# A change to a kernel

A Trainium2 kernel in Tile. Each change is traced through the code before it is run; then its result is given, and at the end why.

## The inputs

From the reference program:

~~~python
D_MODEL = 1024
BATCH = 1
SEQ = 256
DEPTH = 2
D_CONV = D_MODEL
CONV_GROUPS = 8
SHORT_CONV_K = 3
D_RNN = D_MODEL
RNN_HEADS = 4
RNN_HEAD_DIM = D_RNN // RNN_HEADS
RNN_CONV_K = 4
LRU_C = 8.0
N_BRANCH = 2
D_FF = 2816
D_IN = 3 * D_CONV + 2 * D_RNN + N_BRANCH * D_MODEL
SPLITS = (D_CONV, 2 * D_CONV, 3 * D_CONV, 3 * D_CONV + D_RNN, 3 * D_CONV + 2 * D_RNN)
ALPHA = (2.0 * DEPTH) ** 0.25
BETA = (8.0 * DEPTH) ** -0.25
LN_EPS = 1e-5
kernel_name = "hybrid_shortconv_rglru_macaron_deepnorm"
_drawn_inputs = setup_inputs
def setup_inputs(seed: int = 0) -> dict:
    key = jax.random.key(seed)
    ks = jax.random.split(key, 20)
    f32 = jnp.float32
    nrm = lambda k, shape, scale: jax.random.normal(k, shape, f32) * scale
    x = jax.random.normal(ks[0], (BATCH, SEQ, D_MODEL), f32)
    w_in = nrm(ks[1], (DEPTH, D_MODEL, D_IN), D_MODEL ** -0.5)
    b_merge = nrm(ks[2], (DEPTH, N_BRANCH * D_MODEL), 0.1)
    sc_w = nrm(ks[3], (DEPTH, SHORT_CONV_K, D_CONV), SHORT_CONV_K ** -0.5)
    rc_w = nrm(ks[4], (DEPTH, RNN_CONV_K, D_RNN), RNN_CONV_K ** -0.5)
    rc_b = nrm(ks[5], (DEPTH, D_RNN), 0.02)
    rg_w = nrm(ks[6], (DEPTH, 2, RNN_HEADS, RNN_HEAD_DIM, RNN_HEAD_DIM), RNN_HEAD_DIM ** -0.5)
    rg_b = nrm(ks[7], (DEPTH, 2, D_RNN), 0.1)
    u = jax.random.uniform(ks[8], (DEPTH, D_RNN), f32, 0.9, 0.999)
    s_a = u ** (1.0 / LRU_C)
    a_param = jnp.log(s_a) - jnp.log1p(-s_a)
    w_out_conv = nrm(ks[9], (DEPTH, D_CONV, D_MODEL), D_CONV ** -0.5)
    w_out_rnn = nrm(ks[10], (DEPTH, D_RNN, D_MODEL), D_RNN ** -0.5)
    w_o = nrm(ks[11], (DEPTH, D_MODEL, D_MODEL), BETA * D_MODEL ** -0.5)
    ffn_w1 = nrm(ks[12], (DEPTH, 2, D_MODEL, 2 * D_FF), D_MODEL ** -0.5)
    ffn_w2 = nrm(ks[13], (DEPTH, 2, D_FF, D_MODEL), BETA * D_FF ** -0.5)
    ln_g = 1.0 + nrm(ks[14], (DEPTH, 3, D_MODEL), 0.02)
    ln_b = nrm(ks[15], (DEPTH, 3, D_MODEL), 0.02)
    return {"x": x, "w_in": w_in, "b_merge": b_merge, "sc_w": sc_w, "rc_w": rc_w,
            "rc_b": rc_b, "rg_w": rg_w, "rg_b": rg_b, "a_param": a_param,
            "w_out_conv": w_out_conv, "w_out_rnn": w_out_rnn, "w_o": w_o,
            "ffn_w1": ffn_w1, "ffn_w2": ffn_w2, "ln_g": ln_g, "ln_b": ln_b}
def setup_inputs(seed=0):
    import zlib
    import numpy as np
    out = dict(_drawn_inputs(seed))
    spreads = {}
    factors = {'b_merge': 5.035, 'rc_b': 3.927, 'rg_b': 8.0}
    for name, (base, spread) in spreads.items():
        noise = np.random.default_rng([zlib.crc32(name.encode()), seed]).standard_normal(out[name].shape)
        drawn = base * np.exp(spread * noise) if base else spread * noise
        out[name] = __import__('jax').numpy.asarray(drawn.astype(out[name].dtype))
    for name, factor in factors.items():
        out[name] = (out[name] * factor).astype(out[name].dtype)
    return out
~~~

## The kernel

This version passes the check below.

~~~python
import math
from contextlib import ExitStack
import concourse.bass as bass
import concourse.tile as tile
from concourse import mybir
from concourse.masks import make_identity
from concourse._compat import with_exitstack
F32 = mybir.dt.float32
F32R = mybir.dt.float32r
AF = mybir.ActivationFunctionType
ALU = mybir.AluOpType
P = 128
NBUF = 6
NRAW = 4
NSLOT = 22
LAG = 3
LOOK = 6
NFILL = 2
MIX = [
    (t.rstrip("0123"), int(t[-1]) if t[-1].isdigit() else 0)
    for t in (
        "x0 c0 x1 v0 x2 b0 rg0 x3 c1 rg1 v1 rg2 b1 rg3 sqrt c2 v2 b2 c3 v3 b3 lru0 gb0 lru1 "
        "wc0 wc1 wc2 lru2 wc3 ga0 ga1 lru3 ga2 ga3 y0 y1 y2 y3 gb1 gb2 gb3 wr0 wr1 wr2 wr3"
    ).split()
]
class Unit:
    def __init__(self, srcs, shape):
        self.srcs, self.shape = srcs, shape
@with_exitstack
def trunk_kernel(
    ctx: ExitStack,
    tc: tile.TileContext,
    x: bass.AP,
    w_in: bass.AP,
    b_merge: bass.AP,
    sc_w: bass.AP,
    rc_w: bass.AP,
    rc_b: bass.AP,
    rg_w: bass.AP,
    rg_b: bass.AP,
    a_param: bass.AP,
    w_out_conv: bass.AP,
    w_out_rnn: bass.AP,
    w_o: bass.AP,
    ffn_w1: bass.AP,
    ffn_w2: bass.AP,
    ln_g: bass.AP,
    ln_b: bass.AP,
    out: bass.AP,
):
    nc = tc.nc
    _, S, D = x.shape
    DEPTH = w_in.shape[0]
    DFF = ffn_w2.shape[2]
    NT = S // P
    KD = D // P
    KF = DFF // P
    NPF = KF // 2
    ALPHA = (2.0 * DEPTH) ** 0.25
    EPS = 1e-5
    GC = math.sqrt(2.0 / math.pi)
    NPAIR = KD // 2
    const = ctx.enter_context(tc.tile_pool(name="const", bufs=1))
    praw = ctx.enter_context(tc.tile_pool(name="praw", bufs=NRAW))
    phi = ctx.enter_context(tc.tile_pool(name="phi", bufs=NBUF))
    plo = ctx.enter_context(tc.tile_pool(name="plo", bufs=NBUF))
    act = ctx.enter_context(tc.tile_pool(name="act", bufs=NSLOT))
    small = ctx.enter_context(tc.tile_pool(name="small", bufs=4))
    pw = ctx.enter_context(tc.tile_pool(name="pw", bufs=8, space=bass.MemoryType.PSUM))
    def slot(name, dt=F32):
        return act.tile([P, 2, S], dt, tag="s", name=name)
    def bank(name):
        return pw.tile([P, 512], F32, tag="w", name=name)
    def f(ap):
        return ap.bitcast(F32)
    ident = const.tile([P, P], F32, name="ident")
    xtok = const.tile([P, NT, D], F32, name="xtok")
    xh = const.tile([P, KD, S], F32R, name="xh")
    xl = const.tile([P, KD, S], F32R, name="xl")
    gB = const.tile([P, D], F32, name="gB")
    bB = const.tile([P, D], F32, name="bB")
    NV = 13 * KD
    O_BM, O_SC, O_RC, O_RB, O_RG, O_A = 0, 2 * KD, 5 * KD, 9 * KD, 10 * KD, 12 * KD
    vec = const.tile([P, DEPTH, NV], F32, name="vec")
    hbm = const.tile([P, DEPTH, 2 * KD], F32, name="hbm")
    hrg = const.tile([P, DEPTH, 2 * KD], F32, name="hrg")
    sp2 = const.tile([P, DEPTH, KD], F32, name="sp2")
    tiny = const.tile([P, 1], F32, name="tiny")
    mhalf = const.tile([P, 1], F32, name="mhalf")
    def load_x(hh):
        for t in range(NT):
            cols = slice(hh * 512, (hh + 1) * 512)
            nc.sync.dma_start(out=xtok[:, t, cols], in_=x[0, t * P : (t + 1) * P, cols])
    rows = []
    def load_vectors():
        for l in range(DEPTH):
            r = const.tile([NV, P], F32, name=f"rows{l}")
            for src, o, n in (
                (b_merge[l], O_BM, 2 * KD),
                (sc_w[l].rearrange("k d -> (k d)"), O_SC, 3 * KD),
                (rc_w[l].rearrange("k d -> (k d)"), O_RC, 4 * KD),
                (rc_b[l], O_RB, KD),
                (rg_b[l].rearrange("k d -> (k d)"), O_RG, 2 * KD),
                (a_param[l], O_A, KD),
            ):
                nc.sync.dma_start(out=r[o : o + n, :], in_=src.rearrange("(r p) -> r p", p=P))
            rows.append(r)
    def vectors_pe():
        ps = bank("vps")
        for l in range(DEPTH):
            nc.tensor.transpose(ps[:, l * NV : (l + 1) * NV], rows[l], ident[:NV, :NV])
        nc.scalar.copy(vec.rearrange("p l v -> p (l v)"), ps[:, : DEPTH * NV])
    def vectors_post():
        nc.vector.tensor_scalar_mul(hbm, vec[:, :, O_BM : O_BM + 2 * KD], 0.5)
        nc.vector.tensor_scalar_mul(hrg, vec[:, :, O_RG : O_RG + 2 * KD], 0.5)
        a = vec[:, :, O_A : O_A + KD]
        shp = [P, DEPTH, KD]
        t = {n: const.tile(shp, F32, name=f"sp_{n}") for n in ("na", "e", "base", "d", "q", "acc")}
        nc.vector.scalar_tensor_tensor(t["na"], a, -1.0, a, op0=ALU.mult, op1=ALU.min)
        nc.gpsimd.memset(t["base"], math.e)
        nc.gpsimd.tensor_tensor(t["e"], t["base"], t["na"], op=ALU.pow)
        nc.vector.tensor_scalar_add(t["d"], t["e"], 2.0)
        nc.vector.reciprocal(t["d"], t["d"])
        nc.vector.tensor_mul(t["d"], t["d"], t["e"])
        nc.vector.tensor_mul(t["q"], t["d"], t["d"])
        nc.vector.tensor_scalar_mul(t["acc"], t["q"], 1.0 / 19)
        for n in (17, 15, 13, 11, 9, 7, 5, 3):
            nc.vector.scalar_tensor_tensor(
                t["acc"], t["acc"], 1.0 / n, t["q"], op0=ALU.add, op1=ALU.mult
            )
        nc.vector.scalar_tensor_tensor(t["acc"], t["acc"], 1.0, t["d"], op0=ALU.add, op1=ALU.mult)
        nc.vector.tensor_scalar(t["na"], a, -1.0, 0.0, op0=ALU.mult, op1=ALU.max)
        nc.vector.scalar_tensor_tensor(
            t["na"], t["acc"], 2.0, t["na"], op0=ALU.mult, op1=ALU.add
        )
        nc.vector.tensor_scalar_mul(sp2, t["na"], 2.0)
    units = []
    def unit(srcs, shape):
        units.append(Unit(srcs, shape))
        return units[-1]
    def unit_a(w, c0):
        return unit([(0, w[:, c0 : c0 + 256].rearrange("(k p) c -> p k c", p=P))], (KD, 256))
    def unit_b(w, q):
        return unit([(0, w[q * 256 : (q + 1) * 256, :].rearrange("(k p) c -> p k c", p=P))], (2, D))
    def unit_half(parts, h):
        n = 512 // len(parts)
        srcs = []
        for i, (w, c0) in enumerate(parts):
            s = w[h * 512 : (h + 1) * 512, c0 : c0 + n].rearrange("(k p) c -> p k c", p=P)
            srcs.append((i * n, s))
        return unit(srcs, (4, 512))
    def emit_unit(u, parts=1, first=False):
        raw = praw.tile([P, 2048], F32, tag="raw", name="raw")
        hi = phi.tile([P, 2048], F32R, tag="hi", name="hi")
        lo = plo.tile([P, 2048], F32R, tag="lo", name="lo")
        view = lambda t: t.rearrange("p (a b) -> p a b", b=u.shape[-1])
        n, m = u.shape[0] // parts, 2048 // parts
        for i in range(parts):
            for c0, src in u.srcs:
                nc.sync.dma_start(
                    out=view(raw)[:, i * n : (i + 1) * n, c0 : c0 + src.shape[-1]], in_=src[:, i * n : (i + 1) * n, :]
                )
            part = slice(i * m, (i + 1) * m)
            (nc.vector.tensor_copy if first else nc.scalar.copy)(hi[:, part], raw[:, part])
            nc.vector.tensor_sub(lo[:, part], raw[:, part], f(hi[:, part]))
        u.h, u.l = view(hi), view(lo)
    def mm(ps, lhs, rhs, first, last):
        nc.tensor.matmul(ps, lhs, rhs, start=first, stop=last)
    def mm_cols(ps, u, c, xs, first=True, last=True):
        for k, ah, al in xs:
            mm(ps, u.h[:, k, c : c + P], ah, first and k == xs[0][0], False)
        for k, ah, al in xs:
            mm(ps, u.h[:, k, c : c + P], al, False, False)
        for k, ah, al in xs:
            mm(ps, u.l[:, k, c : c + P], ah, False, last and k == xs[-1][0])
    def split(name, v):
        h, lo = slot(name + "h", F32R), slot(name + "l", F32R)
        nc.scalar.copy(h, v)
        nc.vector.tensor_sub(lo, v, f(h))
        return h, lo
    steps = []
    def step(pe=None, post=None, free=0, need=()):
        steps.append((pe, post, free, need))
    def x_pairs():
        return [(k, xh[:, k, :], xl[:, k, :]) for k in range(KD)]
    def transpose_x(t, hh):
        ps = bank("xT")
        for i in range(4):
            c = 4 * hh + i
            nc.tensor.transpose(ps[:, i * P : (i + 1) * P], xtok[:, t, c * P : (c + 1) * P], ident)
        v = ps.rearrange("p (k s) -> p k s", s=P)
        dh = xh[:, 4 * hh : 4 * hh + 4, t * P : (t + 1) * P]
        dl = xl[:, 4 * hh : 4 * hh + 4, t * P : (t + 1) * P]
        nc.scalar.copy(dh, v)
        nc.vector.tensor_sub(dl, v, f(dh))
    def load_gb(l, n):
        nc.sync.dma_start(out=gB, in_=ln_g[l, n : n + 1, :].broadcast_to([P, D]))
        nc.sync.dma_start(out=bB, in_=ln_b[l, n : n + 1, :].broadcast_to([P, D]))
    def layer_norm(t, acc, c, last):
        st = small.tile([P, len(acc), 6], F32, tag="st", name="st")
        mv = small.tile([P, 2], F32, tag="mv", name="mv")
        rs = small.tile([P, 1], F32, tag="rs", name="rs")
        z = xtok[:, t, :]
        for i, (c0, n, ps) in enumerate(acc):
            zc = z[:, c0 : c0 + n]
            nc.vector.scalar_tensor_tensor(zc, ps, c, zc, op0=ALU.mult, op1=ALU.add)
            nc.vector.bn_stats(st[:, i, :], zc)
        nc.vector.bn_aggr(mv, st)
        nc.vector.tensor_scalar_add(rs, mv[:, 1:2], EPS)
        nc.gpsimd.tensor_tensor(rs, rs, mhalf, op=ALU.pow)
        for hh in range(2):
            s_ = slice(hh * 512, (hh + 1) * 512)
            nc.vector.scalar_tensor_tensor(z[:, s_], z[:, s_], mv[:, 0:1], gB[:, s_], op0=ALU.subtract, op1=ALU.mult)
            nc.vector.scalar_tensor_tensor(z[:, s_], z[:, s_], rs, bB[:, s_], op0=ALU.mult, op1=ALU.add)
            if last:
                nc.sync.dma_start(out=out[0, t * P : (t + 1) * P, s_], in_=z[:, s_])
            elif t == 0:
                transpose_x(t, hh)
    def form_b(us, stat, c, l, n, last):
        Q = len(us)
        cuts = [[(0, 512), (512, 512)] for _ in range(NT)]
        if last:
            cuts[NT - 1] = [(0, 256), (256, 256), (512, 256), (768, 256)]
        acc = {}
        def pe(q, t, i):
            c0, n_ = cuts[t][i]
            if q == 0:
                acc[t, i] = bank("acc")[:, :n_]
            for kk in range(2):
                sh, sl = stat(q, kk, t)
                wh, wl = us[q].h[:, kk, c0 : c0 + n_], us[q].l[:, kk, c0 : c0 + n_]
                mm(acc[t, i], sh, wh, q == 0 and kk == 0, False)
                mm(acc[t, i], sl, wh, False, False)
                mm(acc[t, i], sh, wl, False, q == Q - 1 and kk == 1)
        for q in range(Q - LAG):
            step(lambda q=q: [pe(q, t, i) for t in range(NT) for i in range(len(cuts[t]))],
                 (lambda: load_gb(l, n)) if q == 0 else None, 1, [us[q]])
        for t in range(NT):
            for i in range(len(cuts[t])):
                for q in range(Q - LAG, Q):
                    free = int(t == NT - 1 and i == len(cuts[t]) - 1)
                    step(lambda q=q, t=t, i=i: pe(q, t, i), None, free, [us[q]])
            step(None, lambda t=t: layer_norm(t, [(*cuts[t][i], acc[t, i]) for i in range(len(cuts[t]))], c, last))
    def filler(us, post, tokens_first):
        ps = {}
        nb = len(us) // 2
        def pe(t, b, h):
            if h == 0:
                ps[t, b] = bank("fill")
            u, p_, o = us[2 * b + h], ps[t, b], t * P
            ks = [4 * h + kk for kk in range(4)]
            for kk, k in enumerate(ks):
                mm(p_, xh[:, k, o : o + P], u.h[:, kk, :], k == 0, False)
            for kk, k in enumerate(ks):
                mm(p_, xl[:, k, o : o + P], u.h[:, kk, :], False, False)
            for kk, k in enumerate(ks):
                mm(p_, xh[:, k, o : o + P], u.l[:, kk, :], False, k == KD - 1)
        order = [(t, b, h) for t in range(NT) for b in range(nb) for h in range(2)]
        if not tokens_first:
            order = [(t, b, h) for b in range(nb) for h in range(2) for t in range(NT)]
        for i, (t, b, h) in enumerate(order):
            if tokens_first and i == len(order) // 2:
                step(lambda: (transpose_x(1, 0), transpose_x(1, 1)))
            if not tokens_first and (t, b, h) in ((0, 0, 0), (0, 0, 1)):
                step(lambda h=h: [transpose_x(t, h) for t in range(NT)])
            step(lambda t=t, b=b, h=h: pe(t, b, h), (lambda t=t, b=b: post(t, b, ps[t, b])) if h == 1 else None,
                 int(t == 1), [us[2 * b + h]])
        step(None, lambda: nc.scalar.mul(xtok, xtok, ALPHA))
    def ffn(l, i, n, last):
        w1, w2 = ffn_w1[l, i], ffn_w2[l, i]
        hs = {}
        fill = [unit_half([(w1, 256 * b), (w1, DFF + 256 * b)], h) for b in range(NFILL) for h in range(2)]
        ga, up = {}, {}
        for j in range(NFILL, NPF):
            ga[j] = unit_a(w1, 256 * j)
            up[j] = unit_a(w1, DFF + 256 * j)
        us = [unit_b(w2, q) for q in range(NPF)]
        def swish(g, u, shape, name):
            v = slot(name)
            o = v.rearrange("p a b -> p (a b)")[:, : shape]
            nc.scalar.activation(o, g, AF.Tanh, scale=0.5)
            nc.vector.scalar_tensor_tensor(o, o, 1.0, g, op0=ALU.add, op1=ALU.mult)
            nc.vector.tensor_mul(o, o, u)
            return v
        tok = {}
        def post_fill(t, b, ps):
            tok[t, b] = swish(ps[:, 0:256], ps[:, 256:512], 256, "hf")
        filler(fill, post_fill, (l, i) != (0, 0))
        def fill_transposes(b):
            ps = bank("hT")
            h, lo = slot("h0h", F32R), slot("h0l", F32R)
            for t in range(NT):
                v = tok[t, b].rearrange("p a b -> p (a b)")
                for c in range(2):
                    nc.tensor.transpose(ps[:, c * S + t * P : c * S + (t + 1) * P], v[:, c * P : (c + 1) * P], ident)
            p3 = ps.rearrange("p (c s) -> p c s", s=S)
            nc.scalar.copy(h, p3)
            nc.vector.tensor_sub(lo, p3, f(h))
            hs[b] = h, lo
        banks = {}
        def pe(j, which, u):
            b = bank("gu")
            banks[j, which] = b
            for c in range(2):
                mm_cols(b[:, c * S : (c + 1) * S], u, c * P, x_pairs())
        def post(j):
            v = swish(banks[j, 0], banks[j, 1], 512, "hv")
            hs[j] = split("h", v)
        for j in range(NFILL, NPF):
            step(lambda j=j: pe(j, 0, ga[j]), None, 1, [ga[j]])
            if j == NFILL:
                for b in range(NFILL):
                    step(lambda b=b: fill_transposes(b))
            step(lambda j=j: pe(j, 1, up[j]), lambda j=j: post(j), 1, [up[j]])
        form_b(us, lambda q, kk, t: [v[:, kk, t * P : (t + 1) * P] for v in hs[q]], 0.25, l, n, last)
    def mixer(l, n):
        w = w_in[l]
        fill = [unit_half([(w, 3 * D + 512 * b)], h) for b in range(2) for h in range(2)]
        cols = {"c": (w, D), "v": (w, 2 * D), "b": (w, 0), "y": (w, 4 * D), "ga": (w, 5 * D), "gb": (w, 6 * D),
                "wc": (w_out_conv[l], 0), "wr": (w_out_rnn[l], 0)}
        U = {}
        for key, j in MIX:
            if key in cols:
                U[key, j] = unit_a(cols[key][0], cols[key][1] + 256 * j)
            elif (key, j) == ("rg", 0):
                for g in range(2):
                    U["rg", g] = unit(
                        [(0, rg_w[l, g].rearrange("h (i p) j -> p (h i) j", p=P))], (2 * NPAIR, 256)
                    )
        us = [unit_b(w_o[l], q) for q in range(NPAIR)]
        V = lambda o, c: vec[:, l, o + c : o + c + 1]
        T = {}
        B = {}
        def post_fill(t, b, ps):
            T["xt", t, b] = slot("xt").rearrange("p a b -> p (a b)")
            nc.scalar.copy(T["xt", t, b], ps)
        filler(fill, post_fill, True)
        def x_transposes(j):
            B["x", j] = bank("x")
            for c in range(2):
                for t in range(NT):
                    o = (j % 2) * 256 + c * P
                    nc.tensor.transpose(
                        B["x", j][:, c * S + t * P : c * S + (t + 1) * P], T["xt", t, j // 2][:, o : o + P], ident
                    )
        def proj(key, j):
            b = bank(key)
            B[key, j] = b
            for c in range(2):
                mm_cols(b[:, c * S : (c + 1) * S], U[key, j], c * P, x_pairs())
        def ch(b, c):
            return b[:, c * S : (c + 1) * S]
        def post_x(j):
            ps, xc = B["x", j], slot("xc")
            for c in range(2):
                g = 2 * j + c
                nc.scalar.activation(
                    xc[:, c, :], ch(ps, c), AF.Identity, scale=V(O_RC + 3 * KD, g), bias=V(O_RB, g)
                )
                for d in (1, 2, 3):
                    nc.vector.scalar_tensor_tensor(
                        xc[:, c, d:], ch(ps, c)[:, : S - d], V(O_RC + (3 - d) * KD, g), xc[:, c, d:],
                        op0=ALU.mult, op1=ALU.add,
                    )
            T["xc", j] = xc
            T["xs", j] = split("xc", xc)
        def post_c(j):
            T["cs", j] = slot("cs")
            nc.scalar.copy(T["cs", j].rearrange("p a b -> p (a b)"), B["c", j])
        def post_v(j):
            cv, o = T["cs", j], slot("cvc")
            flat = cv.rearrange("p a b -> p (a b)")
            nc.vector.tensor_mul(flat, flat, B["v", j])
            for c in range(2):
                g = 2 * j + c
                nc.scalar.activation(o[:, c, :], cv[:, c, :], AF.Copy, scale=V(O_SC + 2 * KD, g))
                for d in (1, 2):
                    nc.vector.scalar_tensor_tensor(
                        o[:, c, d:], cv[:, c, : S - d], V(O_SC + (2 - d) * KD, g), o[:, c, d:],
                        op0=ALU.mult, op1=ALU.add,
                    )
            T["cvc", j] = o
        def post_b(j):
            o = T["cvc", j].rearrange("p a b -> p (a b)")
            nc.vector.tensor_mul(o, o, B["b", j])
            T["yc", j] = split("yc", T["cvc", j])
        def rg(g, hd):
            b = bank("rg")
            B["rg", g] = b
            h, lo = T["xs", hd]
            for c in range(2):
                mm_cols(ch(b, c), U["rg", g], c * P, [(2 * hd + i, h[:, i, :], lo[:, i, :]) for i in range(2)])
        def post_rg(hd):
            ti, s = slot("ti"), slot("s")
            for c in range(2):
                ck = 2 * hd + c
                nc.scalar.activation(
                    ti[:, c, :], ch(B["rg", 0], c), AF.Tanh, scale=0.5, bias=hrg[:, l, ck : ck + 1]
                )
            for c in range(2):
                ck = 2 * hd + c
                nc.scalar.activation(
                    s[:, c, :], ch(B["rg", 1], c), AF.Tanh, scale=0.5, bias=hrg[:, l, KD + ck : KD + ck + 1]
                )
            for c in range(2):
                ck = 2 * hd + c
                sp = sp2[:, l, ck : ck + 1]
                nc.scalar.activation(s[:, c, :], s[:, c, :], AF.Tanh, scale=sp, bias=sp)
            xc = T["xc", hd]
            nc.vector.scalar_tensor_tensor(xc, ti, 1.0, xc, op0=ALU.add, op1=ALU.mult)
            T["s", hd] = s
        def sqrt_all():
            for hd in range(NPAIR):
                T["y", hd] = slot("y")
                nc.scalar.activation(T["y", hd], T["s", hd], AF.Sqrt, bias=tiny)
        def lru(hd):
            s, y, e = T["s", hd], T["y", hd], T["xc", hd]
            d, q, a = slot("d"), slot("q"), slot("a")
            nc.scalar.activation(q, y, AF.Square)
            nc.vector.scalar_tensor_tensor(d, s, 1.0, y, op0=ALU.add, op1=ALU.mult)
            nc.vector.reciprocal(d, d)
            nc.vector.tensor_add(q, q, s)
            nc.vector.tensor_mul(q, q, d)
            nc.scalar.activation(a, q, AF.Square)
            nc.vector.scalar_tensor_tensor(a, s, 1.0, a, op0=ALU.add, op1=ALU.mult)
            nc.scalar.activation(a, a, AF.Copy, scale=-0.5, bias=1.0)
            nc.vector.tensor_mul(q, q, e)
            nc.vector.tensor_copy(q[:, :, 0:1], e[:, :, 0:1])
            for c in range(2):
                nc.vector.tensor_tensor_scan(d[:, c, :], a[:, c, :], q[:, c, :], 0.0, op0=ALU.mult, op1=ALU.add)
            T["h", hd] = d
        def post_y(j):
            ps, v = B["y", j], slot("gv")
            o = v.rearrange("p a b -> p (a b)")
            nc.scalar.activation(o, ps, AF.Square)
            nc.scalar.activation(o, o, AF.Copy, scale=0.044715, bias=1.0)
            nc.vector.tensor_mul(o, o, ps)
            nc.scalar.activation(o, o, AF.Tanh, scale=GC)
            nc.vector.scalar_tensor_tensor(o, o, 1.0, ps, op0=ALU.add, op1=ALU.mult)
            nc.vector.tensor_mul(v, v, T["h", j])
            T["yr", j] = split("yr", v)
        def gate(key, j, o):
            t = slot(key)
            for c in range(2):
                ck = o + 2 * j + c
                nc.scalar.activation(
                    t[:, c, :], ch(B[key, j], c), AF.Tanh, scale=0.5, bias=hbm[:, l, ck : ck + 1]
                )
            T[key, j] = t
        def out_proj(key, src, j):
            b = bank(key)
            B[key, j] = b
            xs = [(k, T[src, k // 2][0][:, k % 2, :], T[src, k // 2][1][:, k % 2, :]) for k in range(KD)]
            for c in range(2):
                for part in (xs[: KD - 2], xs[KD - 2 :]):
                    mm_cols(ch(b, c), U[key, j], c * P, part, part[0][0] == 0, part[0][0] > 0)
        def post_wc(j):
            T["ya", j] = slot("ya")
            nc.scalar.copy(T["ya", j].rearrange("p a b -> p (a b)"), B["wc", j])
        def post_ga(j):
            gate("ga", j, 0)
            y = T["ya", j]
            nc.vector.scalar_tensor_tensor(y, T["ga", j], 1.0, y, op0=ALU.add, op1=ALU.mult)
        def post_gb(j):
            gate("gb", j, KD)
        def post_wr(j):
            m = T["gb", j]
            t = m.rearrange("p a b -> p (a b)")
            nc.vector.scalar_tensor_tensor(t, t, 1.0, B["wr", j], op0=ALU.add, op1=ALU.mult)
            nc.vector.scalar_tensor_tensor(m, m, 0.25, T["ya", j], op0=ALU.mult, op1=ALU.add)
            T["m", j] = split("m", m)
        post = {"x": post_x, "c": post_c, "v": post_v, "b": post_b, "rg": post_rg, "y": post_y, "wc": post_wc,
                "ga": post_ga, "gb": post_gb, "wr": post_wr}
        for key, j in MIX:
            after = lambda key=key, j=j: post[key](j)
            if key == "sqrt":
                step(None, sqrt_all)
            elif key == "lru":
                step(None, lambda j=j: lru(j))
            elif key == "x":
                step(lambda j=j: x_transposes(j), after)
            elif key == "rg":
                step(lambda j=j: (rg(0, j), rg(1, j)), after, 2 * int(j == NPAIR - 1), [U["rg", 0], U["rg", 1]])
            elif key in ("wc", "wr"):
                src = {"wc": "yc", "wr": "yr"}[key]
                step(lambda key=key, j=j, src=src: out_proj(key, src, j), after, 1, [U[key, j]])
            else:
                step(lambda key=key, j=j: proj(key, j), after, 1, [U[key, j]])
        form_b(us, lambda q, kk, t: [v[:, kk, t * P : (t + 1) * P] for v in T["m", q]], 0.5, l, n, False)
    for l in range(DEPTH):
        ffn(l, 0, 0, False)
        mixer(l, 1)
        ffn(l, 1, 2, l == DEPTH - 1)
    nc.scalar.preload_act_table(AF.Tanh)
    make_identity(nc, ident)
    nc.vector.memset(tiny, 1e-30)
    nc.vector.memset(mhalf, -0.5)
    for hh in range(2):
        load_x(hh)
        emit_unit(units[hh], 2, hh == 0)
    done, freed = 2, 0
    for i, (pe, post, free, need) in enumerate(steps):
        while done < min(len(units), freed + LOOK):
            emit_unit(units[done])
            done += 1
        if pe:
            pe()
        if post:
            post()
        freed += free
        if i == 8:
            load_vectors()
        if i == 16:
            vectors_pe()
            vectors_post()
_INS = ["x", "w_in", "b_merge", "sc_w", "rc_w", "rc_b", "rg_w", "rg_b", "a_param",
        "w_out_conv", "w_out_rnn", "w_o", "ffn_w1", "ffn_w2", "ln_g", "ln_b"]
_OUTS = [((1, 256, 1024), "float32")]
def kernel(**inputs):
    import numpy as _np
    import concourse.bacc as _bacc
    import concourse.tile as _tile
    from concourse import mybir as _mybir
    from concourse.bass_utils import run_bass_kernel_spmd as _run
    nc = _bacc.Bacc("TRN2", target_bir_lowering=False, num_devices=1)
    arrays, args = {}, []
    for name in _INS:
        a = _np.ascontiguousarray(inputs[name])
        arrays[f"in_{name}_dram"] = a
        args.append(nc.dram_tensor(f"in_{name}_dram", a.shape, _mybir.dt.from_np(a.dtype), kind="ExternalInput").ap())
    for i, (shape, dtype) in enumerate(_OUTS):
        dt = _mybir.dt.from_np(_np.dtype(dtype))
        args.append(nc.dram_tensor(f"out_{i}_dram", shape, dt, kind="ExternalOutput").ap())
    with _tile.TileContext(nc) as tc:
        trunk_kernel(tc, *args)
    r = _run(nc, [arrays], core_ids=[0])
    got = tuple(r.results[0][f"out_{i}_dram"] for i in range(len(_OUTS)))
    return got[0]
~~~

## The check

Each version is built for the chip and then run in the instruction-level simulator with its race detector on. The run must end, and the outputs must be finite and agree with the reference within bounds. A version can fail by a data race, a semaphore race, a deadlock, NaN or inf, wrong values, a read of memory that it has not written, or a refusal by the build. The simulator fills memory that was never written with NaN and refuses most reads of bytes that still belong to an earlier tile. Tile gives a tile its slot at its first write; tiles of one tag take their slots in the order in which the code first writes them, while other ready work may be reordered; a deadlock over slots is found when the kernel is built.

## Change 1, to the kernel above

~~~diff
--- before.py
+++ after.py
@@ -12,7 +12,7 @@
 P = 128
 NBUF = 6
 NRAW = 4
-NSLOT = 22
+NSLOT = 14
 LAG = 3
 LOOK = 6
 NFILL = 2
@@ -77,6 +77,8 @@
     xtok = const.tile([P, NT, D], F32, name="xtok")
     xh = const.tile([P, KD, S], F32R, name="xh")
     xl = const.tile([P, KD, S], F32R, name="xl")
+    yh = const.tile([P, KD, S], F32R, name="yh")
+    yl = const.tile([P, KD, S], F32R, name="yl")
     gB = const.tile([P, D], F32, name="gB")
     bB = const.tile([P, D], F32, name="bB")
     NV = 13 * KD
@@ -173,8 +175,11 @@
             mm(ps, u.h[:, k, c : c + P], al, False, False)
         for k, ah, al in xs:
             mm(ps, u.l[:, k, c : c + P], ah, False, last and k == xs[-1][0])
-    def split(name, v):
-        h, lo = slot(name + "h", F32R), slot(name + "l", F32R)
+    def split(name, v, j=NPAIR):
+        if j < NPAIR:
+            h, lo = yh[:, 2 * j : 2 * j + 2, :], yl[:, 2 * j : 2 * j + 2, :]
+        else:
+            h, lo = slot(name + "h", F32R), slot(name + "l", F32R)
         nc.scalar.copy(h, v)
         nc.vector.tensor_sub(lo, v, f(h))
         return h, lo
@@ -305,7 +310,7 @@
                 mm_cols(b[:, c * S : (c + 1) * S], u, c * P, x_pairs())
         def post(j):
             v = swish(banks[j, 0], banks[j, 1], 512, "hv")
-            hs[j] = split("h", v)
+            hs[j] = split("h", v, j - 5 if j >= 5 else NPAIR)
         for j in range(NFILL, NPF):
             step(lambda j=j: pe(j, 0, ga[j]), None, 1, [ga[j]])
             if j == NFILL:
@@ -383,7 +388,7 @@
         def post_b(j):
             o = T["cvc", j].rearrange("p a b -> p (a b)")
             nc.vector.tensor_mul(o, o, B["b", j])
-            T["yc", j] = split("yc", T["cvc", j])
+            T["yc", j] = split("yc", T["cvc", j], j)
         def rg(g, hd):
             b = bank("rg")
             B["rg", g] = b
@@ -438,7 +443,7 @@
             nc.scalar.activation(o, o, AF.Tanh, scale=GC)
             nc.vector.scalar_tensor_tensor(o, o, 1.0, ps, op0=ALU.add, op1=ALU.mult)
             nc.vector.tensor_mul(v, v, T["h", j])
-            T["yr", j] = split("yr", v)
+            T["yr", j] = split("yr", v, j)
         def gate(key, j, o):
             t = slot(key)
             for c in range(2):
@@ -450,10 +455,10 @@
         def out_proj(key, src, j):
             b = bank(key)
             B[key, j] = b
-            xs = [(k, T[src, k // 2][0][:, k % 2, :], T[src, k // 2][1][:, k % 2, :]) for k in range(KD)]
-            for c in range(2):
-                for part in (xs[: KD - 2], xs[KD - 2 :]):
-                    mm_cols(ch(b, c), U[key, j], c * P, part, part[0][0] == 0, part[0][0] > 0)
+            xs = [(k, yh[:, k, :], yl[:, k, :]) for k in range(KD)]
+            for c in range(2):
+                for part in (xs,) if src == "yc" else (xs[: KD - 2], xs[KD - 2 :]):
+                    mm_cols(ch(b, c), U[key, j], c * P, part, part[0][0] == 0, part[-1][0] == KD - 1)
         def post_wc(j):
             T["ya", j] = slot("ya")
             nc.scalar.copy(T["ya", j].rearrange("p a b -> p (a b)"), B["wc", j])
~~~

### Trace

1. The hunks in order.
- `NSLOT` 22 → 14: pool `act`, tag "s", has 14 slots of [128, 2, 256] fp32, 2 KiB per partition each.
- New const tiles `yh`, `yl`: [128, 8, 256] F32R, 8 KiB per partition each.
- `split` takes `j`; for `j < NPAIR` (4) it writes `yh`/`yl` chunks `2j:2j+2` instead of two slots.
- FFN `post(j)`: j = 5..8 go to `yh`/`yl` pairs 0..3; j = 2, 3, 4, 9, 10 use slots.
- `post_b`: "yc" j goes to pair j.
- `post_y`: "yr" j goes to pair j.
- `out_proj`: reads `yh`/`yl`; "yc" runs in one part of 8 chunks; the stop flag becomes `part[-1][0] == KD - 1`.

2. SBUF space. The pool loses 8 × 2 = 16 KiB and const gains 16 KiB. The total is unchanged.

3. Operand legality. `nc.scalar.copy(h, v)` and `tensor_sub(lo, v, f(h))` write F32R SBUF views of shape [128, 2, 256], starting at partition 0, which matches `v`. Matmul operands `yh[:, k, :]` are [128, 256] F32R in SBUF.

4. Flags in `out_proj`. For "yc", part = k 0..7: first = (0 == 0) true, last = (7 == 7) true. For "yr": part k 0..5 has first true, last false; part k 6..7 has first false, last true. Group c = 0 finishes before c = 1 starts in the same bank. The Trainium skill page "PSUM — Partial Sum Buffer" states that a starting matmul clears written-bits over the bank, not data, so the finished c = 0 columns keep their sums.

5. Who writes `yh`/`yl` before each read? In MIX, b0..b3 write pairs 0..3, then wc0..wc3 read all 8 chunks. y0..y3 come after wc3 and overwrite the pairs; wr0..wr3 read after y3. In the FFN, pairs 0..3 are written at j = 5..8 (NPF = 11) and read by `form_b` at q = 5..8. Each overwrite follows its last reader in program order, and Tile orders these write-after-read accesses on one tile. Values are right if the build schedules.

6. FFN slot count. `form_b`'s `pe(q, ...)` needs `us[q]`, units emitted late, so all `hs` live until then. Slots held at the end: `hs[0]`, `hs[1]` (4), j = 2, 3, 4 (6), j = 9, 10 (4) = 14, plus "hv" for j = 10 while it is split: 15 against 14. Can early `form_b` work free `hs[0]`? At post(10): 12 held, "hv" takes the 13th, "hh" the 14th, "hl" waits. `hs[0]` is released after `pe(0, t, i)`, which needs `us[0]` and four "acc" banks (six when `last`). `us[0]` was emitted by look-ahead, and its hi/lo slot is freed by an earlier ga/up unit. The banks wait only on older "gu" banks, whose readers in `swish` are done. `pe(0, ...)` does not read `hs[10]`, so it runs and frees two slots. The FFN does not deadlock.

7. Mixer, counting tag "s" in write order. The filler writes four "xt": 4.
- x0: xc0, xs0 h/l → 7. c0: cs0 → 8.
- x1: xc1, xs1 h/l → 11; the transposes of x1 release the two b = 0 "xt" tiles → 9.
- v0: cvc0 → 10, cs0 released → 9.
- x2: three more → 12. b0: cvc0 released → 11.
- rg0: xs0 released → 9; ti, s → 11; ti released → 10.
- x3: "xt" b = 1 released → 8; three more → 11. c1: 12.
- rg1: −2, +2, −1 → 11. v1: 11. rg2: 10. b1: 9. rg3: 8.
Left are xc0..3 and s0..3, and no point so far exceeds 14.

8. `sqrt_all` writes y0..3 → 12. These 12 are read in `lru`: `s, y, e = T["s", hd], T["y", hd], T["xc", hd]`. Then c2: cs2 → 13; v2: cvc2 → 14, cs2 released → 13; b2 releases cvc2 → 12. c3, v3, b3 repeat this and end at 12. The peak is exactly 14 and fits.

9. `lru(0)` starts with 12 held and 2 free. The `slot()` calls run d, q, a, but slots come at first write.
- `activation(q, y, AF.Square)`: q → 13.
- `scalar_tensor_tensor(d, s, 1.0, y, ...)`: d → 14. This is the last read of y0, so y0 is released → 13.
- `activation(a, q, AF.Square)`: a → 14. Its input q needs only `reciprocal`, `tensor_add`, `tensor_mul` in place.
- s0 is released after `scalar_tensor_tensor(a, s, ...)`, xc0 after `tensor_copy(q[:, :, 0:1], e[:, :, 0:1])`, q and a after the scans. d stays as h0.
Held: 9 + h0 = 10. The release of y0 after the write of d closes the suspicion of 15 live tiles.

10. Remainder of the mixer.
- gb0 → 11 (held until wr0). lru1: q 12, d 13, y1 out 12, a 13; ends at 6 + h0, h1, gb0 = 9.
- wc0..2: ya0..2 → 12. lru2: q 13, d 14, y2 out 13, a 14; ends at 3 + 3 h + gb0 + 3 ya = 10.
- wc3 → 11. ga0, ga1: transient, peak 12. lru3: 12, 13, 12, 13; ends at 4 h + gb0 + 4 ya = 9.
- ga2, ga3 transient. y0..3: gv transient, each h released → 5.
- gb1..3 → 8. wr j: mh, ml +2, then gb j and ya j −2; peak 10, ending with 8 "m" tiles.
No count passes 14.

11. Section boundaries. After the mixer, the "m" tiles are released by `form_b` matmuls before the layer norm; the next filler depends on `xh`, written from that norm's output. FFN start: 4 "hf"; `fill_transposes(0)` adds 2 and frees 2, likewise b = 1 → 4. Then j = 2: hv + 2 → 7, ending 6; j = 4 ends at 10; j = 5..8 peak 11; j = 9 peaks 13, ends 12. This agrees with step 6.

12. Step 6 rechecked for the units. Tags "hi"/"lo" have 6 slots. `us[0..]` follow ga10/up10 in unit order, and the `scalar.copy`/`tensor_sub` of `us[0]` come before post(10) in the code. `us[0]` needs only the slot of a unit six places earlier, freed by matmuls on `xh`/`xl`. For `last`: six "acc" banks plus the two "gu" banks of j = 10 make 8, and those are released by `swish` before the split. One doubt remains: release of `hs[0]` comes from instructions later in program order than the waiting `tensor_sub(lo, ...)`. These are TensorE matmuls, independent of it, and the scheduler may move ready work ahead; how it does so is not printed, and the Trainium skill does not say.

13. Weighing. Flags, indices and write-before-read all close. The mixer peaks at exactly 14 in v2, v3, lru0 and lru2, each resolved by a release earlier in program order. The riskiest access is the write of "hl" in post(10), the 15th live tile, closed by `mm(acc[t, i], sh, wh, q == 0 and kk == 0, False)` and its companions for q = 0, which free `hs[0]` without needing it. A slot deadlock at build is the remaining possibility; a pass is forecast.

Verdict before the run: it passes the check (chance of passing: 72 in 100).

### Result

The version passed the check. It also gave the right result on a Trainium2 chip.

## Why change 1 passed

A near version deadlocked:

~~~text
DeadlockException: Deadlock detected!
Tile hl_963 (needed by I-965, InstTensorTensor from kernel.py::184) is waiting for a slot of tag 's' of pool 'act' (bufs=14); all of that tag's slots are held by h0h_388, h0h_397, h0l_389, h0l_398, hh_458, hh_576, hh_726, hh_844, hh_962, hl_459, hl_577, hl_727, hl_845, hv_958.
Tile acc_1436 (needed by I-1437, InstMatmult from kernel.py::170) is waiting for a slot of tag 'w' of pool 'pw' (bufs=8); all of that tag's slots are held by gu_1027, gu_1088, gu_1143, gu_1204, gu_1259, gu_1320, gu_1375, gu_972.
[cut]
~~~

From that version to this one:

~~~diff
--- before.py
+++ after.py
@@ -311,5 +311,5 @@
         def post(j):
             v = swish(banks[j, 0], banks[j, 1], 512, "hv")
-            hs[j] = split("h", v, NPF - 1 - j)
+            hs[j] = split("h", v, j - 5 if j >= 5 else NPAIR)
         for j in range(NFILL, NPF):
             step(lambda j=j: pe(j, 0, ga[j]), None, 1, [ga[j]])
~~~

The tightest place is tag "s" in the FFN. Each `hs` pair kept in slots stays live until `form_b` reads it.

The deciding rule comes from the code and the message, not from a skill page: a write that finds all 14 slots held proceeds only if the matmuls that free `hs[0]` can get "acc" banks without waiting on that write.

With `j - 5 if j >= 5 else NPAIR`, j = 5..8 go to `yh`/`yl`. The first overflow is "hl" at j = 10: 12 held, plus "hv" and "hh". No "gu" bank follows j = 10, and `swish` has already read its two. So `pe(0, t, i)` gets its banks and frees two slots.

With `NPF - 1 - j`, j = 2..6 take slots and the overflow comes at j = 6. The message lists 4 h0 tiles, 5 "hh", 4 "hl" and `hv_958`, which makes 14, with `hl_963` waiting. `acc_1436` waits on 8 "gu" banks, likely those of j = 7..10. Their `swish` needs "hv" slots, which are first written after `hl_963`. That closes the cycle.

This version also gave the right result on the chip.

The trace in hindsight. Steps 6 and 12 decided it: the 15th tile at post(10) is freed by `pe(0, ...)`, with banks available.

False, all harmless:
- Step 7, "xc1, xs1 h/l → 11": the transposes free both "xt" tiles first, so the count is 9.
- Step 10, "peak 10": "ya" is last read before `split`, so the peak is 9.
- Step 11, "released by `form_b` matmuls before the layer norm": "m" 1..3 are still read for t = 1 after the t = 0 norm.

Step 12 rested on scheduler behaviour that is not printed. The pass settles that doubt: the later matmuls ran ahead of the waiting write.

To carry over. When a pool's `bufs` shrinks, count the live tiles at each first write. Where the count exceeds `bufs`, check that the instructions that free a slot can get their own PSUM banks without a later write of the blocked tag.
